# A change to a kernel

A Trainium2 kernel in Tile. Each change is traced through the code before it is run; then its result is given, and at the end why.

## The inputs

From the reference program:

~~~python
D_MODEL = 2048
BATCH = 1
SEQ = 256
DEPTH = 2
N_EVEN = (DEPTH + 1) // 2
N_ODD = DEPTH // 2
BRANCH = D_MODEL // 2
RMS_EPS = 1e-6
NEG = -1e30
GATE_FLOOR = 1e-20
Q_BLOCK = 128
HG_HEADS = 8
HG_DK = BRANCH // HG_HEADS
HG_DV = BRANCH // HG_HEADS
HG_CHUNK = 64
DF_HEADS = 8
DF_DH = BRANCH // (2 * DF_HEADS)
DF_DV = 2 * DF_DH
GD_HEADS = 8
GD_DK = BRANCH // GD_HEADS
GD_DV = BRANCH // GD_HEADS
GD_CONV = 4
GD_CHUNK = 64
SB_HEADS = 8
SB_DH = BRANCH // SB_HEADS
EVEN_IN = 8 * BRANCH
ODD_SIZES = (BRANCH, BRANCH, BRANCH, BRANCH, GD_HEADS, GD_HEADS, BRANCH, BRANCH, BRANCH, BRANCH)
ODD_IN = sum(ODD_SIZES)
kernel_name = 'hybrid_hgrn2_diffattn_gdn_stickbreak'
_drawn_inputs = setup_inputs
def setup_inputs(seed: int = 0) -> dict:
    key = jax.random.key(seed)
    ks = jax.random.split(key, 16)
    f32 = jnp.float32
    def gain(k, shape):
        return 1.0 + 0.02 * jax.random.normal(k, shape, f32)
    x = jax.random.normal(ks[0], (BATCH, SEQ, D_MODEL), f32)
    norm_pre = gain(ks[1], (DEPTH, D_MODEL))
    norm_post = gain(ks[2], (DEPTH, D_MODEL))
    ev_w_in = jax.random.normal(ks[3], (N_EVEN, D_MODEL, EVEN_IN), f32) * D_MODEL ** -0.5
    ev_w_out = jax.random.normal(ks[4], (N_EVEN, 2 * BRANCH, D_MODEL), f32) * (2 * BRANCH) ** -0.5
    hg_lb_logits = 0.5 * jax.random.normal(ks[5], (N_EVEN, BRANCH), f32)
    hg_norm = gain(ks[6], (N_EVEN, HG_DV))
    df_lambda = 0.1 * jax.random.normal(ks[7], (N_EVEN, 4, DF_DH), f32)
    df_norm = gain(ks[8], (N_EVEN, DF_DV))
    od_w_in = jax.random.normal(ks[9], (N_ODD, D_MODEL, ODD_IN), f32) * D_MODEL ** -0.5
    od_w_out = jax.random.normal(ks[10], (N_ODD, 2 * BRANCH, D_MODEL), f32) * (2 * BRANCH) ** -0.5
    gd_conv = jax.random.normal(ks[11], (N_ODD, GD_CONV, 3 * BRANCH), f32) * GD_CONV ** -0.5
    gd_a_log = jnp.log(jax.random.uniform(ks[12], (N_ODD, GD_HEADS), f32, 1.0, 16.0))
    dt = jnp.exp(jax.random.uniform(ks[13], (N_ODD, GD_HEADS), f32, math.log(1e-3), math.log(1e-1)))
    gd_dt_bias = dt + jnp.log(-jnp.expm1(-dt))
    gd_norm = gain(ks[14], (N_ODD, GD_DV))
    return {'x': x, 'norm_pre': norm_pre, 'norm_post': norm_post,
            'ev_w_in': ev_w_in, 'ev_w_out': ev_w_out, 'hg_lb_logits': hg_lb_logits,
            'hg_norm': hg_norm, 'df_lambda': df_lambda, 'df_norm': df_norm,
            'od_w_in': od_w_in, 'od_w_out': od_w_out, 'gd_conv': gd_conv,
            'gd_a_log': gd_a_log, 'gd_dt_bias': gd_dt_bias, 'gd_norm': gd_norm}
def setup_inputs(seed=0):
    import zlib
    import numpy as np
    out = dict(_drawn_inputs(seed))
    spreads = {}
    factors = {}
    for name, (base, spread) in spreads.items():
        noise = np.random.default_rng([zlib.crc32(name.encode()), seed]).standard_normal(out[name].shape)
        drawn = base * np.exp(spread * noise) if base else spread * noise
        out[name] = jnp.asarray(drawn.astype(out[name].dtype))
    for name, factor in factors.items():
        out[name] = (out[name] * factor).astype(out[name].dtype)
    return out
~~~

## The kernel

This version passes the check below. Parts that the changes do not touch are left out, as marked.

~~~python
from contextlib import nullcontext
import itertools
import math
import numpy as np
import concourse.bass as bass
import concourse.tile as tile
from concourse import mybir
from concourse._compat import with_exitstack
from concourse.masks import make_identity
F32 = mybir.dt.float32
F32R = mybir.dt.float32r
U8 = mybir.dt.uint8
AF = mybir.ActivationFunctionType
ALU = mybir.AluOpType
AX = mybir.AxisListType
P = 128
D = 2048
T = 256
NT = T // P
KT = D // P
BR = 1024
H = 8
DH = 128
EPS = 1e-6
FLOOR = 1e-20
SEC, MIX, TMP, RAW, SPL = 10, 7, 5, 3, 6
LEAD, WARM = 4, 11
AHEAD, EVAC, SQP = 500, 500, 600
LAG, TRLAG, LAGV, LAGM, LAGS, FSLAG = 200, 60, 350, 150, 360, 600
CZAHEAD = 110
LEVELS = (1, 2, 4, 8, 16, 32, 64)
FEAT, TOK = (P, 8), (512, 2)
# ... lines 33 to 44 left out
OUT = [(c, *TOK) for c in range(0, D, 512)]
def panel_starts(layout):
    at = itertools.accumulate((D * n for _, n, _ in layout), initial=0)
    return {c: a for (c, _, _), a in zip(layout, at)}
C_PRE = 0
C_LB = C_PRE + 2 * KT
C_GAIN = C_LB + H
C_CONV = C_GAIN + 3
C_ALOG = C_CONV + 4 * 24
C_DTB = C_ALOG + H
C_LAM = C_DTB + H
C_END = C_LAM + 4 * 64
@with_exitstack
def trunk(ctx, tc, x_in, xt_in, small_in, post_in, w_in0, w_out0, w_in1, w_out1, cf_in, cm_in, cx_in, out):
    nc = tc.nc
    cp = ctx.enter_context(tc.tile_pool(name="cp", bufs=1))
    sec = ctx.enter_context(tc.tile_pool(name="sec", bufs=SEC))
    wp = ctx.enter_context(tc.tile_pool(name="wp", bufs=3))
    tp = ctx.enter_context(tc.tile_pool(name="tp", bufs=TMP))
    dp = ctx.enter_context(tc.tile_pool(name="dp", bufs=1, space=bass.MemoryType.DRAM))
    pp = ctx.enter_context(tc.tile_pool(name="pp", bufs=4, space=bass.MemoryType.PSUM))
    pm = ctx.enter_context(tc.tile_pool(name="pm", bufs=4, space=bass.MemoryType.PSUM))
    serial = itertools.count()
    def ins_of(i):
        return i.ins if hasattr(i, "ins") else i
    def half(name):
        return sec.tile([P, 1024], F32, tag="s4", name=name)
    def mid(name):
        return sec.tile([P, 1024], F32, tag="m4", bufs=MIX, name=name)
    def t2(name):
        return tp.tile([P, 512], F32, tag="t2", name=name)
    def bank(name):
        return pm.tile([P, 512], F32, tag="pm", name=name)
    def bank_p(name):
        return pp.tile([P, 512], F32, tag="pp", name=name)
    def b4(m, n=4):
        return m[:, None, :].to_broadcast([P, n, P])
    def cs(a):
        return slice(a * P, (a + 1) * P)
    def r4(v, n=4):
        return v.rearrange("p (a t) -> p a t", a=n)
    def view(v, offset, *dims):
        return bass.AP(v.tensor, v.offset + offset, [list(v.ap[0])] + [list(d) for d in dims])
    def r16(v):
        return v.rearrange("p (c j) -> p c j", c=16)
    def load_x(src, name):
        xs = [[half(f"{name}{tt}{c}") for c in range(2)] for tt in range(NT)]
        for tt in range(NT):
            for c in range(2):
                nc.sync.dma_start(xs[tt][c], src[tt * P : (tt + 1) * P, c * 1024 : (c + 1) * 1024])
        return xs
# ... lines 96 to 98 left out
    def panel_of(w, k0, nk, c0, ncol):
        flat, starts = w
        a = starts[c0] + k0 * P * ncol
        return flat[a : a + P * nk * ncol].rearrange("(p k c) -> p k c", p=P, k=nk)
    nc.scalar.preload_act_table_set("natural_log_exp_and_others")
    sm = cp.tile([P, C_LAM], F32, name="sm")
    xT = [half(f"xT{i}") for i in range(4)]
    ready = {(0, BR + h * P): wp.tile([P, 8, P], F32, tag="raw", bufs=RAW, name=f"rfirst{h}") for h in range(LEAD)}
    before = None
    def at_start(dst, src):
        nonlocal before
        with tc.high_priority(), tc.issue_after(before) if before is not None else nullcontext():
            before = ins_of(nc.sync.dma_start(dst, src))
    def panel_at_start(h, k0, nk):
        at_start(ready[0, BR + h * P][:, k0 : k0 + nk, :], panel_of(w_in0, 0, 8, BR + h * P, P)[:, k0 : k0 + nk, :])
    def xt_at_start(k, n=2):
        at_start(xT[k // 4][:, k % 4 * T : (k % 4 + n) * T], xt_in[:, k * T : (k + n) * T])
# ... lines 116 to 128 left out
    ident = cp.tile([P, P], F32, name="ident")
    make_identity(nc, ident)
    cf = cp.tile([P, 5, P], F32, name="cf")
    upper, ones, negm, pair = (cf[:, i, :] for i in range(4))
    strict, later, below = negm, pair, cf[:, 4, :]
    cm = cp.tile([P, 7, P], U8, name="cm")
    upmask = {m: cm[:, i, :] for i, m in enumerate(LEVELS[1:])}
    apart = cm[:, 6, :]
    def load_constants():
        nc.sync.dma_start(cf[:, :4, :], cf_in[:, : 4 * P].rearrange("p (a b) -> p a b", b=P))
        cm_f = half("cmf")[:, : 7 * P]
        nc.sync.dma_start(cm_f, cm_in)
        nc.gpsimd.tensor_copy(cm, r4(cm_f, 7))
    idle = tp.tile([P, 512], mybir.dt.bfloat16, tag="t2", name="idle")
    nc.vector.memset(idle, 0.0)
    ps = bank("idle")
    for _ in range(WARM):
        nc.tensor.matmul(ps, idle[:, :P], idle, start=True, stop=True)
    xmid = dp.tile([T, D], F32, name="xmid")
    kc = cp.tile([P, 4], F32, name="kc")
# ... lines 149 to 154 left out
    def load_w(w, k0, nk, c0, ncol, name, lead=0, behind=None):
        with nullcontext() if lead == 1 else tc.high_priority(offset=lead or AHEAD):
            raw = wp.tile([P, nk, ncol], F32, tag="raw", bufs=RAW, name=f"r{name}")
            with tc.issue_after(first):
                nc.sync.dma_start(raw, panel_of(w, k0, nk, c0, ncol))
            wh = wp.tile([P, nk, ncol], F32R, tag="wh", bufs=SPL, name=f"h{name}")
            with tc.issue_after(behind) if behind is not None else nullcontext():
                split_w[0] = ins_of(nc.scalar.copy(wh, raw))
            wl = wp.tile([P, nk, ncol], F32R, tag="wl", bufs=SPL, name=f"l{name}")
            nc.vector.tensor_tensor(wl, raw, wh.bitcast(F32), ALU.subtract)
        return wh, wl
    def proj_tok(act, w, c0, ncol, evac, name, late=False, lead=False, behind=None):
        nk = 2
        ps = [bank_p(f"pt{name}_{tt}") for tt in range(NT)]
        def panel(tt, k0, wh, wl):
            for k in range(nk):
                xh, xl = act(k0 + k)
                for i, (a, b) in enumerate(((xh, wh), (xl, wh), (xh, wl))):
                    nc.tensor.matmul(
                        ps[tt][:, :ncol], a[:, cs(tt)], b[:, k, :],
                        start=(k0 + k == 0 and i == 0), stop=(k0 + k == KT - 1 and i == 2),
                    )
        def load(k0):
            return load_w(
                w, k0, nk, c0, ncol, f"{name}_{k0}", CZAHEAD if lead and 4 <= k0 < 8 else 0, behind if k0 >= 6 else None
            )
# ... lines 181 to 198 left out
    def mm_feat(ps, act, k0, nk, wh, wl):
        for k in range(nk):
            nc.tensor.matmul(ps, wh[:, k, :], act(k0 + k, both=True), start=k0 + k == 0, stop=False)
        for k in range(nk):
            nc.tensor.matmul(ps[:, :T], wl[:, k, :], act(k0 + k)[0], start=False, stop=k0 + k == KT - 1)
    def joined(ps, d):
        v = tp.tile([P, T], F32, tag="jn", bufs=2, name=f"jn{next(serial)}")
        nc.scalar.copy(v, ps[:, T:])
        nc.vector.tensor_tensor(d, ps[:, :T], v, ALU.add)
    def proj_feat(act, w, c0, evac, name):
        ps = bank_p(f"pf{name}")
        for k0 in range(0, KT, 8):
            mm_feat(ps, act, k0, 8, *load_w(w, k0, 8, c0, P, f"{name}_{k0}"))
        with tc.high_priority(offset=EVAC):
            evac(ps)
    def act_pair(name):
        v = wp.tile([P, 8, 2, T], F32R, tag="act", bufs=3, name=name)
        return v[:, :, 0, :], v[:, :, 1, :], v.rearrange("p k a t -> p k (a t)")
    def mm(*a, lag=LAG, **k):
        with tc.high_priority(offset=-lag):
            return nc.tensor.matmul(*a, **k)
    def tr(*a, lag=LAG):
        with tc.high_priority(offset=-lag):
            return nc.tensor.transpose(*a)
    def split_rows(pair, j, src, gain, name):
        hi, lo = pair[:2]
        ps = bank(f"tr{name}_{j}")
# ... lines 226 to 235 left out
    def tables():
        nc.scalar.preload_act_table_set("natural_log_exp_and_others")
    def other_table(func, vs, before=None):
        for v in vs:
            with tc.issue_after(before) if before is not None else nullcontext():
                before = ins_of(nc.scalar.activation(v, v, func))
        with tc.high_priority(), tc.issue_after(before):
            tables()
    def rsqrt_small(o, ssq, scale, eps=None):
        n = o.shape[-1]
        t = tp.tile([P, 24], F32, tag="rs", bufs=4, name=f"rs{next(serial)}")
# ... lines 247 to 261 left out
    def pre_gain(layer, k):
        return sm[:, C_PRE + layer * KT + k : C_PRE + layer * KT + k + 1]
    def act_of(pairs):
        def parts(k, both=False):
            v = pairs[k // 8]
            return v[2][:, k % 8, :] if both else (v[0][:, k % 8, :], v[1][:, k % 8, :])
        return parts
    def row_rstd(xs, tt, o, junk):
        st = tp.tile([P, 4], F32, tag="st", bufs=4, name=f"st{next(serial)}")
        for c in range(2):
            nc.scalar.activation(junk(c), xs[tt][c], AF.Square, accum_out=st[:, c : c + 1])
        nc.vector.tensor_tensor(st[:, 2:3], st[:, 0:1], st[:, 1:2], ALU.add)
        rsqrt_small(o, st[:, 2:3], 1.0 / D)
    def split_cols(layer, pairs, xs, d, tt):
        hi, lo = pairs[d // 2][:2]
        ps = bank(f"trh{layer}_{d}{tt}")
# ... lines 278 to 288 left out
    def norm_rows(layer, rs, mm=mm):
        rrow = tp.tile([P, T], F32, tag="rrow", bufs=1, name=f"rrow{layer}")
        ps = bank(f"rrow{layer}")
        ones_r = t2(f"ones{layer}")[:, :P]
        nc.gpsimd.memset(ones_r, 1.0)
        for tt in range(NT):
            dg = t2(f"dg{layer}{tt}")[:, :P]
            nc.vector.tensor_scalar(dg, ident, rs[:, tt : tt + 1], None, op0=ALU.mult)
            mm(ps[:, cs(tt)], ones_r, dg, start=True, stop=True)
        nc.vector.tensor_copy(rrow, ps[:, :T])
        def copy_r(h, ps, d):
            joined(ps, d)
            nc.vector.tensor_tensor(d, d, rrow, ALU.mult)
        return rrow, copy_r
    def head_rms(ps, osb, rms, name, eps=None):
        nc.vector.tensor_copy(osb, ps)
        sq = t2(f"sq{name}")
        nc.scalar.activation(sq, ps, AF.Square)
        ss = tp.tile([P, 24], F32, tag="rs", bufs=4, name=f"ss{name}")[:, :4]
        nc.vector.tensor_reduce(ss, r4(sq), axis=AX.X, op=ALU.add)
        rsqrt_small(rms, ss, 1.0 / DH, eps)
    def gated_mix(o, rms, z, gain, name):
        pair = act_pair(name)
        for hb in range(2):
            for tt in range(NT):
                for a in range(4):
                    s = slice(tt * 512 + a * P, tt * 512 + (a + 1) * P)
                    i = tt * H + hb * 4 + a
                    nc.vector.scalar_tensor_tensor(
# ... lines 318 to 325 left out
    def out_proj(layer, pairs, w, xsrc, after):
# ... lines 327 to 334 left out
        st = [tp.tile([P, 8], F32, tag="yst", bufs=2, name=f"yst{layer}{tt}") for tt in range(NT)]
        for c in range(4):
            def evac(tt, ps, c=c):
                s = slice(c % 2 * 512, c % 2 * 512 + 512)
                jk = t2(f"yj{layer}_{tt}_{c}")
                r = st[tt][:, 5:6]
                with tc.high_priority(offset=AHEAD) if c == 3 else nullcontext():
                    nc.scalar.activation(jk, ps, AF.Square, accum_out=st[tt][:, c : c + 1])
                    if c == 3:
                        nc.vector.tensor_reduce(st[tt][:, 4:5], st[tt][:, 0:4], axis=AX.X, op=ALU.add)
                        last[0] = rsqrt_small(r, st[tt][:, 4:5], 1.0 / D)
                    nc.vector.tensor_tensor(ys[tt][c // 2][:, s], ps, gp[c // 2][:, s], ALU.mult)
                if c < 3:
                    return
                for d in range(4):
                    s = slice(d % 2 * 512, d % 2 * 512 + 512)
                    y, x = ys[tt][d // 2][:, s], xs[tt][d // 2][:, s]
                    nc.vector.scalar_tensor_tensor(x, y, r, x, op0=ALU.mult, op1=ALU.add)
                    after(tt, d, xs)
            proj_tok(act_of(pairs), w, c * 512, 512, evac, f"o{layer}_{c}", late=c == 3)
        return xs, ys, last[0]
    def store_cols(dst, xs, tt, d):
        nc.sync.dma_start(
            dst[tt * P : (tt + 1) * P, d * 512 : (d + 1) * 512], xs[tt][d // 2][:, d % 2 * 512 : d % 2 * 512 + 512]
        )
    def tok_section(act, w, c0, name, row, silu=False):
        dst = [half(f"{name}{c}") for c in range(2)]
        for c in range(2):
            def evac(tt, ps, c=c):
                d = dst[c][:, tt * 512 : (tt + 1) * 512]
                i = nc.scalar.activation(d, ps, AF.Copy, scale=row[:, tt : tt + 1])
                if silu and tt == NT - 1 and c == 1:
                    other_table(AF.Silu, dst, ins_of(i))
            proj_tok(act, w, c0 + c * 512, 512, evac, f"{name}{c}")
        return dst
    def feat_section(act, w, c0, name, evac, after=None, lead=None):
        dst = [half(f"{name}{hb}") for hb in range(2)]
        for h in range(H):
            hb, a = h // 4, h % 4
            d = dst[hb][:, a * T : (a + 1) * T]
            if lead and h < len(lead):
                with tc.high_priority(offset=EVAC):
                    evac(h, lead[h], d)
            else:
                proj_feat(act, w, c0 + h * DH, lambda ps: evac(h, ps, d), f"{name}{h}")
            if after is not None and a == 3:
                after(hb, dst[hb])
        return dst
    def silu_half(hb, d):
        other_table(AF.Silu, [d])
    def gain_col(i):
        return sm[:, C_GAIN + i : C_GAIN + i + 1]
    pairs0 = [act_pair(f"hT0_{i}") for i in range(2)]
    act = act_of(pairs0)
    def split_xt(k):
        (hi, lo, _), v, g = pairs0[k // 8], xT[k // 4][:, k % 4 * T : (k % 4 + 1) * T], pre_gain(0, k)
        nc.scalar.activation(hi[:, k % 8, :], v, AF.Copy, scale=g)
        nc.vector.scalar_tensor_tensor(
            lo[:, k % 8, :], v, g, hi[:, k % 8, :].bitcast(F32), op0=ALU.mult, op1=ALU.subtract
        )
    at_start(sm[:, C_LB:], small_in[:, C_LB:C_LAM])
    lamv = t2("lamv")[:, : 4 * 64]
    at_start(lamv, small_in[:, C_LAM:])
    rs0 = cp.tile([P, NT], F32, name="rs0")
    def square_sums(behind):
        for v in xT:
            with tc.issue_after(behind):
                nc.scalar.activation(v, v, AF.Square)
        a, b = xT[0], xT[2]
        nc.vector.tensor_tensor(a, a, xT[1], ALU.add)
        nc.vector.tensor_tensor(b, b, xT[3], ALU.add)
        nc.vector.tensor_tensor(a, a, b, ALU.add)
        nc.vector.tensor_tensor(a[:, 0:512], a[:, 0:512], a[:, 512:1024], ALU.add)
        nc.vector.tensor_tensor(a[:, 0:T], a[:, 0:T], a[:, T:512], ALU.add)
        def over_rows():
            ps = bank("ssq0")
            for tt in range(NT):
                mm(ps[:, tt : tt + 1], a[:, cs(tt)], one_b, start=True, stop=True, lag=0)
            return ps[:, 0:NT]
        return over_rows
    lead = [(bank_p if i < LEAD else bank)(f"pfhf{i}") for i in range(LEAD + 2)]
    bounds = (8, 8, 11, 14, 16)
    for i in range(LEAD):
        raw = ready[0, BR + i * P]
        wh = wp.tile([P, 8, P], F32R, tag="wh", bufs=SPL, name=f"hlead{i}")
        wl = wp.tile([P, 8, P], F32R, tag="wl", bufs=SPL, name=f"llead{i}")
        for a, b in ((0, 4), (4, 8)) if i == 0 else ((0, 8),):
            if i == 0:
                for k in range(a, b):
                    split_xt(k)
            nc.scalar.copy(wh[:, a:b], raw[:, a:b])
            nc.vector.tensor_tensor(wl[:, a:b], raw[:, a:b], wh[:, a:b].bitcast(F32), ALU.subtract)
        for k in range(bounds[i], bounds[i + 1]):
            split_xt(k)
        mm_feat(lead[i], act, 0, 8, wh, wl)
    for i in range(LEAD):
        wh, wl = load_w(w_in0, 8, 8, BR + i * P, P, f"hf{i}_8", 1)
        if i == 2:
            with tc.high_priority(offset=SQP):
                ssq0 = square_sums(split_w[0])
        mm_feat(lead[i], act, 8, 8, wh, wl)
# ... lines 436 to 443 left out
    lb = cp.tile([P, 4, H], F32, name="lb")
    lg = sm[:, C_LB : C_LB + H]
    nc.vector.tensor_tensor(lb[:, 0, :], lg, lg, ALU.subtract)
    nc.scalar.activation(lb[:, 1, :], lb[:, 0, :], AF.Exp)
    nc.vector.reciprocal(lb[:, 2, :], lb[:, 1, :])
    nc.vector.tensor_tensor(lb[:, 1, :], lb[:, 1, :], lb[:, 2, :], ALU.mult)
    nc.vector.tensor_tensor(lb[:, 0, :], lb[:, 1, :], lb[:, 1, :], ALU.subtract)
    nc.vector.tensor_scalar(lb[:, 1, :], lb[:, 0, :], -1.0, 1.0, op0=ALU.mult, op1=ALU.add)
    nc.vector.tensor_scalar(lb[:, 2, :], lb[:, 0, :], 1.0, None, op0=ALU.subtract)
    lam = cp.tile([P, 8], F32, name="lam")
    lj = r4(t2("lj")[:, :P], 2)
    lv = lamv.rearrange("p (a b d) -> p a b d", a=2, b=2)
    nc.vector.tensor_tensor(lj, lv[:, :, 0, :], lv[:, :, 1, :], ALU.mult)
    nc.vector.tensor_reduce(lam[:, 0:2], lj, axis=AX.X, op=ALU.add)
    nc.scalar.activation(lam[:, 2:4], lam[:, 0:2], AF.Exp)
    lam_init = 0.8 - 0.6 * math.exp(-0.3 * 0)
    nc.vector.tensor_tensor(lam[:, 4:5], lam[:, 3:4], lam[:, 2:3], ALU.subtract)
    nc.vector.tensor_scalar(lam[:, 5:6], lam[:, 4:5], lam_init, None, op0=ALU.subtract)
    nlam = lam[:, 5:6]
    nc.vector.tensor_scalar(lam[:, 6:7], gain_col(1), 1.0 - lam_init, None, op0=ALU.mult)
    df_gain = lam[:, 6:7]
    kf = [half(f"kf{hb}") for hb in range(2)]
    def gate_half(hb, d):
        other_table(AF.Sigmoid, [d])
        for a in range(4):
            h, v = hb * 4 + a, d[:, a * T : (a + 1) * T]
            nc.vector.tensor_scalar(
                kf[hb][:, a * T : (a + 1) * T], v, 1.0, lb[:, 2, h : h + 1], op0=ALU.subtract, op1=ALU.mult
            )
            nc.vector.tensor_scalar(v, v, lb[:, 1, h : h + 1], lb[:, 0, h : h + 1], op0=ALU.mult, op1=ALU.add)
        nc.vector.tensor_scalar(d, d, FLOOR, None, op0=ALU.max)
    gate = feat_section(act, wi, BR, "hf", copy_r, gate_half, lead)
    load_constants()
    scd = [None] * 2
    scx = mid("scx")
    def hg_scores(hb, q4):
# ... lines 480 to 483 left out
        leaf = tp.tile([P, 2, 1024], F32, tag="t8", bufs=2, name=f"kq{hb}_0")
        kz, qz = (pairs(leaf[:, i, :]) for i in range(2))
        kp, q0, fp = pairs(ks), pairs(q4), pairs(f4)
        nc.vector.tensor_tensor(qz[:, :, 1], q0[:, :, 1], fp[:, :, 1], ALU.mult)
        nc.vector.reciprocal(kz[:, :, 1], fp[:, :, 1])
        nc.vector.tensor_tensor(kz[:, :, 1], kz[:, :, 1], kp[:, :, 1], ALU.mult)
        nc.scalar.copy(kz[:, :, 0], kp[:, :, 0])
        nc.scalar.copy(qz[:, :, 0], q0[:, :, 0])
        for t in range(2):
            ps = bank(f"dg{hb}{t}")
            for u in range(4):
                o = cs(t * 4 + u)
                mm(ps[:, cs(u)], leaf[:, 0, o], leaf[:, 1, o], start=True, stop=True)
            nc.vector.tensor_tensor(r4(sc[:, t * 512 : (t + 1) * 512]), r4(ps), b4(pair), ALU.mult)
        both = t2(f"sb{hb}")
        k_at = lambda v, g, w, m: view(v, g * 1024 + w * (2 * m + 1), [8 * m, P // m], [4 * m, 2], [2, m])
        q_at = lambda v, g, w, m: view(v, g * 1024 + (1 - w) + w * 2 * m, [8 * m, P // m], [4 * m, 2], [2, m])
# ... lines 501 to 503 left out
        to1 = lambda v, g, i, d: view(v, g * 1024 + i, [T, 4], [8, 32], [4 + d, 2])
        tots = [t2(f"tot{hb}{i}") for i in range(2)]
        tot, used, old = tots[0], 0, None
        for m in LEVELS:
            if m > 1:
                ps = bank(f"l{hb}_{m}")
                for a in range(4):
                    x = view(old, a * T, [2, P])
                    mm(ps[:, cs(a)], view(old, 1024 + a * T, [2, P]), x, start=True, stop=True, lag=LAGV)
                if m == 2:
                    nc.scalar.copy(both, ps)
                else:
                    nc.vector.copy_predicated(r4(both), b4(upmask[m]), r4(ps))
            nx = tp.tile([P, 2, 1024], F32, tag="t8", bufs=2, name=f"kq{hb}_{m}")
            new = nx.rearrange("p a b -> p (a b)")
            if m == 1:
                for g in range(2):
                    t = 1 - g
                    nc.vector.tensor_tensor(to1(new, g, 0, 1), at1(ks, g, 0), at1(f4, g, 1), ALU.mult)
                    nc.scalar.copy(to1(new, g, 2, 1), at1(ks, g, 1))
                    nc.vector.tensor_tensor(to1(new, g, 3, -1), at1(leaf[:, 1, :], t, 1), at1(f4, t, 0), ALU.mult)
                    nc.vector.tensor_tensor(to1(new, g, 1, -1), at1(q4, t, 0), at1(f4, t, 0), ALU.mult)
                of = lambda w: f4.rearrange("p (h t b w) -> p h t b w", h=4, t=2, w=2)[..., w]
                nc.vector.tensor_tensor(view(tot, 0, [64, 4], [T, 2], [1, 64]), of(0), of(1), ALU.mult)
            elif m < 64:
                n = 512 // m
                of = lambda t, w: view(tot, t * n + w, [4, n // 4], [2, 2], [0, m])
                for g in range(2):
                    t = 1 - g
                    nc.vector.tensor_tensor(k_to(new, g, 0, m), k_at(old, g, 0, m), of(g, 1), ALU.mult)
                    nc.scalar.copy(k_to(new, g, 1, m), k_at(old, g, 1, m))
                    nc.vector.tensor_tensor(q_to(new, g, 1, m), q_at(old, g, 1, m), of(t, 0), ALU.mult)
                    nc.scalar.copy(q_to(new, g, 0, m), q_at(old, g, 0, m))
                nt, used = tots[1][:, used : used + n], used + n
                tw = view(tot, 0, [2, n], [1, 2])
                nc.vector.tensor_tensor(nt, tw[:, :, 0], tw[:, :, 1], ALU.mult)
                tot = nt
            else:
                at = lambda i: view(old, i, [T, 4], [2, m])
                to = lambda i: view(new, i, [P, 4], [1, m])
                of = lambda i: view(tot, i, [2, 4], [0, m])
                nc.vector.tensor_tensor(to(0), at(0), of(1), ALU.mult)
                nc.scalar.copy(to(m), at(2 * m + 1))
                nc.vector.tensor_tensor(to(512 + m), at(2 * m), of(8), ALU.mult)
                nc.scalar.copy(to(512), at(1))
            old = new
        ps = bank(f"hx{hb}")
        for a in range(4):
            mm(ps[:, cs(a)], new[:, cs(a)], new[:, 512 + a * P : 512 + (a + 1) * P], start=True, stop=True)
        nc.vector.tensor_copy(scx[:, hb * 512 : (hb + 1) * 512], ps)
        own = lambda t: view(sc, t * P, [T, 4], [1, P])
        nc.vector.copy_predicated(own(1), b4(apart), r4(both))
        ps = bank(f"tl{hb}")
        for a in range(4):
            tr(ps[:, cs(a)], both[:, cs(a)], ident)
        nc.vector.copy_predicated(own(0), b4(apart), r4(ps))
    feat_section(act, wi, 0, "hq", copy_r, hg_scores)
    vt = tok_section(act, wi, 2 * BR, "hi", rs0)
    oa = [mid(f"oa{hb}") for hb in range(2)]
    rms_a = cp.tile([P, NT * H], F32, name="rms_a")
    for hb in range(2):
        for tt in range(NT):
            ps = bank(f"oa{tt}_{hb}")
            for a in range(4):
                o = ps[:, cs(a)]
                if tt == 1:
                    mm(
                        o, scx[:, hb * 512 + a * P : hb * 512 + (a + 1) * P], vt[hb][:, cs(a)], start=True, stop=False
                    )
                mm(
                    o, scd[hb][:, a * T + tt * P : a * T + (tt + 1) * P],
                    vt[hb][:, tt * 512 + a * P : tt * 512 + (a + 1) * P], start=(tt == 0), stop=True,
                )
            c0 = tt * H + hb * 4
            head_rms(ps, oa[hb][:, tt * 512 : (tt + 1) * 512], rms_a[:, c0 : c0 + 4], f"a{tt}{hb}")
    hz = tok_section(act, wi, 3 * BR, "hz", rs0, silu=True)
    mix_a = gated_mix(oa, rms_a, hz, gain_col(0), "mxa")
    dq = feat_section(act, wi, 4 * BR, "dq", copy_r)
    scale = 64.0 ** -0.5
    wt0 = mid("wt0")
    wt1 = [None] * 2
    def df_scores(hb, k):
        wt1[hb] = mid(f"wt1{hb}")
        for hp in (2 * hb, 2 * hb + 1):
            wtok = [t2(f"wtok{hp}{i}") for i in range(2)]
            for tt in range(NT):
                n = (tt + 1) * P
                s = tp.tile([P, 3, 4], F32, tag="dst", bufs=4, name=f"dst{hp}_{tt}")
                mx, sums, rec = (s[:, i, :] for i in range(3))
                es = []
                pvs = [bank(f"ds{hp}_{tt}{c}")[:, : 2 * n].rearrange("p (i s) -> p i s", i=2) for c in range(2)]
                for i in range(2):
                    for c in range(2):
                        r, o = slice(c * 64, (c + 1) * 64), (hp % 2 * 2 + i) * T
                        mm(
                            pvs[c][:, i, :], dq[hb][r, o + tt * P : o + (tt + 1) * P], k[r, o : o + n],
                            start=True, stop=True,
                        )
                for c, pv in enumerate(pvs):
                    nc.vector.tensor_tensor(pv[:, :, n - P : n], pv[:, :, n - P : n], b4(negm, 2), ALU.add)
                    nc.vector.tensor_reduce(mx[:, 2 * c : 2 * c + 2], pv, axis=AX.X, op=ALU.max)
                    m2 = mx[:, 2 * c : 2 * c + 2]
                    nc.vector.tensor_scalar(m2, m2, -scale, None, op0=ALU.mult)
                    e = t2(f"dfe{hp}_{tt}{c}").rearrange("p (i s) -> p i s", i=2)
                    for i in range(2):
                        j = 2 * c + i
                        nc.scalar.activation(
                            e[:, i, :n], pv[:, i, :], AF.Exp, bias=mx[:, j : j + 1], scale=scale,
                            accum_out=sums[:, j : j + 1],
                        )
                    es.append(e)
                nc.vector.reciprocal(rec, sums)
                nc.vector.tensor_scalar(rec[:, 2:4], rec[:, 2:4], nlam, None, op0=ALU.mult)
                for i in range(2):
                    w, e0 = wtok[i][:, tt * P : tt * P + n], es[0][:, i, :n]
                    nc.scalar.activation(e0, e0, AF.Copy, scale=rec[:, i : i + 1])
                    nc.vector.scalar_tensor_tensor(
                        w, es[1][:, i, :n], rec[:, 2 + i : 3 + i], e0, op0=ALU.mult, op1=ALU.add
                    )
            for i in range(2):
                h = hp * 2 + i
                ps = bank(f"dt{h}")
                for j in range(3):
                    tr(ps[:, cs(j)], wtok[i][:, cs(j)], ident, lag=LAGV)
                nc.scalar.copy(wt0[:, cs(h)], ps[:, 0:P])
                nc.scalar.copy(wt1[hb][:, h % 4 * T : (h % 4 + 1) * T], ps[:, P : 3 * P])
    feat_section(act, wi, 5 * BR, "dk", copy_r, df_scores)
    dv = tok_section(act, wi, 6 * BR, "dv", rs0)
    ob = [mid(f"ob{hb}") for hb in range(2)]
    rms_b = cp.tile([P, NT * H], F32, name="rms_b")
    for hb in range(2):
        for tt in range(NT):
            ps = bank(f"ob{tt}_{hb}")
            for a in range(4):
                o, h = ps[:, cs(a)], hb * 4 + a
                v0, v1 = dv[hb][:, cs(a)], dv[hb][:, 512 + a * P : 512 + (a + 1) * P]
                if tt == 0:
                    mm(o, wt0[:, cs(h)], v0, start=True, stop=True)
                else:
                    mm(o, wt1[hb][:, a * T : a * T + P], v0, start=True, stop=False)
                    mm(o, wt1[hb][:, a * T + P : (a + 1) * T], v1, start=False, stop=True)
            c0 = tt * H + hb * 4
            head_rms(ps, ob[hb][:, tt * 512 : (tt + 1) * 512], rms_b[:, c0 : c0 + 4], f"b{tt}{hb}")
    dz = tok_section(act, wi, 7 * BR, "dz", rs0, silu=True)
    mix_b = gated_mix(ob, rms_b, dz, df_gain, "mxb")
    pairs1, turned = [], []
    def mid_cols(tt, d, xs):
        store_cols(xmid, xs, tt, d)
        if tt == 0 and d % 2 == 0:
            pairs1.append(act_pair(f"hT1_{d // 2}"))
        turned.append(split_cols(1, pairs1, xs, d, tt))
    x1, y1, behind = out_proj(0, (mix_a, mix_b), w_out0, x_in, mid_cols)
    rs1 = cp.tile([P, NT], F32, name="rs1")
    for tt in range(NT):
        with tc.issue_after(turned[5 + 2 * tt]):
            row_rstd(x1, tt, rs1[:, tt : tt + 1], lambda c: y1[tt][c])
    rrow, copy_r = norm_rows(1, rs1)
    act = act_of(pairs1)
    wi = w_in1
    nc.sync.dma_start(cf[:, 2:, :], cf_in[:, 4 * P :].rearrange("p (a b) -> p a b", b=P))
    czt = [half(f"cz{c}") for c in range(2)]
    cab = cp.tile([P, NT, 16], F32, name="cab")
    last_z = [None]
    for c0, n in ((0, 348), (348, 346), (694, 346)):
        def evac_z(tt, ps, c0=c0, n=n):
            for c in range(2):
                lo, hi = max(c0, c * 512), min(c0 + n, (c + 1) * 512)
                if lo < hi:
                    d = tt * 512 - c * 512
                    last_z[0] = ins_of(
                        nc.scalar.activation(
                            czt[c][:, d + lo : d + hi], ps[:, lo - c0 : hi - c0], AF.Copy, scale=rs1[:, tt : tt + 1]
                        )
                    )
            if c0 + n > BR:
                nc.vector.tensor_scalar(cab[:, tt, :], ps[:, BR - c0 : n], rs1[:, tt : tt + 1], None, op0=ALU.mult)
        proj_tok(act, wi, 3 * BR + c0, n, evac_z, f"cz{c0}", lead=not c0, behind=None if c0 else behind)
    other_table(AF.Silu, czt, last_z[0])
    gd = cp.tile([P, 15, NT, H], F32, name="gd")
    dtb = sm[:, None, C_DTB : C_DTB + H].to_broadcast([P, NT, H])
    nc.vector.tensor_tensor(gd[:, 0], cab[:, :, 0:H], dtb, ALU.add)
    nc.scalar.activation(gd[:, 1], gd[:, 0], AF.Abs)
    nc.scalar.activation(gd[:, 1], gd[:, 1], AF.Exp, scale=-1.0)
    nc.scalar.activation(gd[:, 1], gd[:, 1], AF.Ln, bias=one_b)
    nc.vector.scalar_tensor_tensor(gd[:, 0], gd[:, 0], 0.0, gd[:, 1], op0=ALU.max, op1=ALU.add)
    nc.scalar.activation(gd[:, 1, 0, :], sm[:, C_ALOG : C_ALOG + H], AF.Exp)
    nc.vector.scalar_tensor_tensor(
        gd[:, 2], gd[:, 0], -1.0, gd[:, 1, 0:1, :].to_broadcast([P, NT, H]), op0=ALU.mult, op1=ALU.mult
    )
    g8 = gd[:, 2]
    nc.scalar.activation(gd[:, 3], cab[:, :, H : 2 * H], AF.Exp, scale=-1.0)
    nc.vector.tensor_scalar(gd[:, 3], gd[:, 3], 1.0, None, op0=ALU.add)
    nc.vector.reciprocal(gd[:, 4], gd[:, 3])
    beta = gd[:, 4]
    gcd = dp.tile([NT * H, P], F32, name="gcd")
    ps = bank("gc")
    mm(ps[0 : NT * H, P : 2 * P], g8.rearrange("p a h -> p (a h)"), upper, start=True, stop=True)
    mm(ps[:, 0:16], upper, g8.rearrange("p a h -> p (a h)"), start=True, stop=True)
    mm(ps[:, 16:24], ones, g8[:, 0, :], start=True, stop=True)
    gct = t2("gct")[0 : NT * H, 0:P]
    nc.vector.tensor_copy(gct, ps[0 : NT * H, P : 2 * P])
    nc.sync.dma_start(gcd, gct)
    gc = gd[:, 6]
    nc.vector.tensor_copy(gc, ps[:, 0:16].rearrange("p (a h) -> p a h", h=H))
    nc.vector.tensor_tensor(gd[:, 7, 0, :], ps[:, 16:24], gd[:, 6, 0, :], ALU.subtract)
    nc.scalar.activation(gd[:, 7, 0, :], gd[:, 7, 0, :], AF.Exp)
    ekd = gd[:, 7, 0, :]
    nc.scalar.activation(gd[:, 8], gc, AF.Exp)
    egc = gd[:, 8]
    nc.vector.tensor_scalar(gd[:, 5], gc, -1.0, None, op0=ALU.mult)
    ngc = gd[:, 5]
    last_conv = [None]
    def conv_section(sidx, name, after):
        def evac(h, ps, y):
            def tap(j):
                c = C_CONV + j * 24 + sidx * H + h
                return sm[:, c : c + 1]
            v = tp.tile([P, T], F32, tag="cvt", bufs=2, name=f"cv{name}{h}")
            joined(ps, v)
            nc.vector.tensor_tensor(v, v, rrow, ALU.mult)
            last_conv[0] = ins_of(nc.scalar.activation(y, v, AF.Copy, scale=tap(3)))
            for d in (1, 2, 3):
                nc.vector.scalar_tensor_tensor(
                    y[:, d:], v[:, : T - d], tap(3 - d), y[:, d:], op0=ALU.mult, op1=ALU.add
                )
        return feat_section(act, wi, sidx * BR, name, evac, after)
    def squared_norms(hb, y, o, put=None):
        for tt in range(NT):
            ps = bank(f"nt{next(serial)}")
            for a in range(4):
                tr(ps[:, cs(a)], y[:, a * T + tt * P : a * T + (tt + 1) * P], ident)
            jk = t2(f"jk{next(serial)}")
            for a in range(4):
                h = hb * 4 + a
                nc.scalar.activation(jk[:, cs(a)], ps[:, cs(a)], AF.Square, accum_out=o[:, tt, h : h + 1])
            if put is not None and tt == 0:
                put(ps)
    ksq, rk, br, nbr2, nbeg, qeps = (gd[:, i] for i in range(9, 15))
    atn, mT = [None] * 2, [None] * 2
    nl, xm = (tp.tile([P, 2048], F32, tag="t8", bufs=2, name=n) for n in ("nl", "xm"))
    kds = cp.tile([P, 2, 512], F32, name="kds")
    def after_k(hb, k):
        silu_half(hb, k)
        h8 = slice(hb * 4, hb * 4 + 4)
        def put_kd(ps):
            for a in range(4):
                h = hb * 4 + a
                nc.scalar.activation(kds[:, hb, cs(a)], ps[:, cs(a)], AF.Copy, scale=ekd[:, h : h + 1])
        squared_norms(hb, k, ksq, put_kd)
        for tt in range(NT):
# ... lines 754 to 759 left out
        at = atn[hb] = mid(f"atn{hb}")
        for tt in range(NT):
            un = f"{hb}{tt}"
            pb = t2(f"bc{un}")
            nc.sync.dma_start(
                pb.rearrange("p (a t) -> p a t", a=4),
                gcd[None, tt * H + hb * 4 : tt * H + hb * 4 + 4, :].to_broadcast([P, 4, P]),
            )
            dlo, dup = t2(f"dlo{un}"), at[:, tt * 512 : (tt + 1) * 512]
            for a in range(4):
                h = hb * 4 + a
                nc.scalar.activation(dlo[:, cs(a)], pb[:, cs(a)], AF.Relu, bias=ngc[:, tt, h : h + 1])
                nc.scalar.activation(dup[:, cs(a)], pb[:, cs(a)], AF.Relu, bias=gc[:, tt, h : h + 1], scale=-1.0)
            nc.scalar.activation(dlo, dlo, AF.Exp, scale=-1.0)
            nc.scalar.activation(dup, dup, AF.Exp, scale=-1.0)
            nc.gpsimd.tensor_tensor(r4(dup), r4(dup), b4(upper), ALU.mult)
            pk = bank(f"kk{un}")
            for a in range(4):
                s = slice(a * T + tt * P, a * T + (tt + 1) * P)
                mm(pk[:, cs(a)], k[:, s], k[:, s], start=True, stop=True)
            for a in range(4):
# ... lines 781 to 784 left out
    def after_q(hb, q):
        silu_half(hb, q)
        k, at = kn[hb], atn[hb]
        squared_norms(hb, q, qeps)
        h8 = slice(hb * 4, hb * 4 + 4)
        nc.vector.tensor_scalar(qeps[:, :, h8], qeps[:, :, h8], EPS, EPS * DH, op0=ALU.add, op1=ALU.mult)
        for tt in range(NT):
            pq = bank(f"kq{hb}{tt}")
            for a in range(4):
                s = slice(a * T + tt * P, a * T + (tt + 1) * P)
                mm(pq[:, cs(a)], k[:, s], q[:, s], start=True, stop=True)
            s = slice(tt * 512, (tt + 1) * 512)
            nc.vector.tensor_tensor(at[:, s], pq, at[:, s], ALU.mult)
    def gd_inverse():
        gb, xb, pr = mid("gb"), t2("xb"), t2("pr")
        g3, x3, p3 = gb.rearrange("p (j i) -> p j i", i=32), r16(xb), r16(pr)
        nc.sync.dma_start(xb, cx_in)
# ... lines 802 to 804 left out
        for b in range(4):
            r = slice(32 * b, 32 * b + 32)
            nc.vector.transpose(
                gb[r].rearrange("p (j u h) -> p j u h", j=32, u=16),
# ... lines 809 to 811 left out
        for c in range(30, -1, -1):
# ... lines 813 to 816 left out
            )
            nc.vector.tensor_reduce(x3[:, r0:, c], p3[:, :m, :n], axis=AX.X, op=ALU.add)
        for b in range(4):
            r = slice(32 * b, 32 * b + 32)
            nc.vector.transpose(xv[r, b], x3[r].rearrange("p c (u h) -> p c u h", u=16))
    def gd_below():
        for hb in range(2):
            mT[hb] = mid(f"mT{hb}")
            for tt in range(NT):
                o = hb * 1024 + tt * 512
                ps = bank(f"mt{hb}{tt}")
                for a in range(4):
                    s = slice(o + a * P, o + (a + 1) * P)
                    mm(ps[:, cs(a)], nl[:, s], xm[:, s], start=True, stop=True)
                nc.vector.tensor_tensor(r4(mT[hb][:, tt * 512 : (tt + 1) * 512]), r4(ps), b4(below), ALU.mult)
    def gd_solve(hb, tt, r):
        def step(w, v, n):
            ps = bank(f"vn{tt}{hb}_{n}")
            for a in range(4):
                mm(ps[:, cs(a)], w(a), v[:, cs(a)], start=True, stop=True)
            return ps
        o = hb * 1024 + tt * 512
        first = t2(f"dr{tt}{hb}")
        nc.scalar.copy(first, step(lambda a: xm[:, o + a * P : o + (a + 1) * P], r, 0))
        v = first
        for n in range(1, 4):
            ps = step(lambda a: mT[hb][:, tt * 512 + a * P : tt * 512 + (a + 1) * P], v, n)
            v = t2(f"vn{tt}s{hb}_{n}")
            nc.vector.tensor_tensor(v, ps, first, ALU.add)
        return v
    kn = conv_section(1, "ck", after_k)
    with tc.high_priority(offset=-FSLAG):
        gd_inverse()
    so = 4 * BR + 16
    sbs = float(DH) ** -0.5
    def copy_scaled(h, ps, d):
        joined(ps, d)
        nc.vector.scalar_tensor_tensor(d, d, sbs, rrow, op0=ALU.mult, op1=ALU.mult)
# ... lines 855 to 859 left out
    for hb in range(2):
        for tt in range(NT):
            ps = bank(f"vt{hb}{tt}")
            for a in range(4):
                tr(ps[:, cs(a)], vc[hb][:, a * T + tt * P : a * T + (tt + 1) * P], ident, lag=LAGV)
            for a in range(4):
                h = hb * 4 + a
                nc.scalar.activation(
                    bv[hb][:, tt * 512 + a * P : tt * 512 + (a + 1) * P], ps[:, cs(a)], AF.Copy,
                    scale=br[:, tt, h : h + 1],
                )
    gd_below()
    oc = [mid(f"oc{hb}") for hb in range(2)]
    rms_c = cp.tile([P, NT * H], F32, name="rms_c")
    for hb in range(2):
        h0 = hb * 4
        u = lambda tt, a: slice(tt * 512 + a * P, tt * 512 + (a + 1) * P)
        t1 = lambda a: slice(a * T + P, (a + 1) * T)
        vn0 = gd_solve(hb, 0, bv[hb])
        p3 = bank(f"s1{hb}")
        for a in range(4):
            mm(p3[:, cs(a)], kds[:, hb, cs(a)], vn0[:, cs(a)], start=True, stop=True)
        s1 = t2(f"s1s{hb}")
        nc.vector.tensor_copy(s1, p3)
        p2 = bank(f"o0{hb}")
        for a in range(4):
            mm(p2[:, cs(a)], atn[hb][:, u(0, a)], vn0[:, cs(a)], start=True, stop=True)
        head_rms(p2, oc[hb][:, 0:512], rms_c[:, h0 : h0 + 4], f"c0{hb}", qeps[:, 0, h0 : h0 + 4])
        p4 = bank(f"ks{hb}")
        for a in range(4):
            mm(p4[:, cs(a)], kn[hb][:, t1(a)], s1[:, cs(a)], start=True, stop=True)
        r1 = t2(f"r1{hb}")
        for a in range(4):
            nc.vector.scalar_tensor_tensor(
                r1[:, cs(a)], p4[:, cs(a)], nbeg[:, 1, h0 + a : h0 + a + 1], bv[hb][:, 512 + a * P : 512 + (a + 1) * P],
                op0=ALU.mult, op1=ALU.add,
            )
        p5 = bank(f"qs{hb}")
        for a in range(4):
            mm(p5[:, cs(a)], qn[hb][:, t1(a)], s1[:, cs(a)], start=True, stop=True)
        qs = t2(f"qs{hb}")
        for a in range(4):
            nc.scalar.activation(qs[:, cs(a)], p5[:, cs(a)], AF.Copy, scale=egc[:, 1, h0 + a : h0 + a + 1])
        vn1 = gd_solve(hb, 1, r1)
        p7 = bank(f"o1{hb}")
        for a in range(4):
            mm(p7[:, cs(a)], atn[hb][:, u(1, a)], vn1[:, cs(a)], start=True, stop=True)
        nc.vector.tensor_tensor(p7, p7, qs, ALU.add)
        head_rms(p7, oc[hb][:, 512:1024], rms_c[:, H + h0 : H + h0 + 4], f"c1{hb}", qeps[:, 1, h0 : h0 + 4])
    mix_c = gated_mix(oc, rms_c, czt, gain_col(2), "mxc")
    ad = [None] * 2
    ax = mid("ax")
    def sb_scores(hb, kh):
        ad[hb] = mid(f"ad{hb}")
        for h in range(4 * hb, 4 * hb + 4):
            a = h % 4
            q, k = sqf[hb][:, a * T : (a + 1) * T], kh[:, a * T : (a + 1) * T]
            ps = bank(f"szz{h}")
            for i, (si, ti) in enumerate(((0, 0), (1, 1), (0, 1))):
                mm(ps[:, cs(i)], k[:, cs(si)], q[:, cs(ti)], start=True, stop=True)
            z = ps[:, : 3 * P]
            l, r = t2(f"sbl{h}")[:, : 3 * P], t2(f"sbr{h}")[:, : 3 * P]
            nc.scalar.activation(l, z, AF.Abs)
            nc.scalar.activation(l, l, AF.Exp, scale=-1.0)
            nc.scalar.activation(l, l, AF.Ln, bias=one_b)
            nc.vector.scalar_tensor_tensor(l, z, 0.0, l, op0=ALU.min, op1=ALU.subtract)
# ... lines 926 to 940 left out
    for hp in range(4):
        ps = bank(f"svo{hp}")
# ... lines 943 to 951 left out
    def gate_d(hb, z):
        silu_half(hb, z)
        nc.vector.tensor_tensor(z, z, od[hb], ALU.mult)
        hi, lo = (v[:, hb * 4 : hb * 4 + 4, :] for v in mix_d[:2])
        nc.scalar.copy(hi, r4(z))
        nc.vector.tensor_tensor(lo, r4(z), hi.bitcast(F32), ALU.subtract)
# ... lines 958 to 965 left out
    negm = np.where(i[None, :] <= i[:, None], 0.0, -1e30).astype(f)
# ... lines 967 to 978 left out
def kernel(**inputs):
# ... lines 980 to 982 left out
    def cols(a, n):
        return a.reshape(n, P).T
    def rows(a):
        return np.broadcast_to(a.reshape(1, -1), (P, a.size))
# ... lines 987 to 1003 left out
    def panels(w, layout):
        parts = [
            w[:, c : c + n].reshape(KT // nk, nk, P, n).transpose(0, 2, 1, 3).reshape(-1) for c, n, nk in layout
        ]
        return np.concatenate(parts)
# ... lines 1009 to 1024 left out
    for name, a in data:
        a = np.ascontiguousarray(a)
        arrays[f"in_{name}"] = a
        aps.append(nc.dram_tensor(f"in_{name}", a.shape, mybir.dt.from_np(a.dtype), kind="ExternalInput").ap())
    o = nc.dram_tensor("out_0", (T, D), F32, kind="ExternalOutput").ap()
# ... lines 1030 to 1034 left out
~~~

## The check

Each version is built for the chip and then run in the instruction-level simulator with its race detector on. The run must end, and the outputs must be finite and agree with the reference within bounds. A version can fail by a data race, a semaphore race, a deadlock, NaN or inf, wrong values, a read of memory that it has not written, or a refusal by the build. The simulator fills memory that was never written with NaN and refuses most reads of bytes that still belong to an earlier tile. Tile gives a tile its slot at its first write; tiles of one tag take their slots in the order in which the code first writes them, while other ready work may be reordered; a deadlock over slots is found when the kernel is built. The race detector takes semaphore waits and drains, with what follows from them, as order. Queue order serves between TensorE's matmuls and transposes, except in the row-tile case below; on another engine it does not order a compute instruction's write after an earlier compute instruction's read, whatever the distance. It also counts as data races, when nothing orders them, two engines on one PSUM bank and 32-partition quadrant, reads included; two matmuls from different row tiles of one tiling mode into one bank and quadrant; and two Pool instructions in which different Q7 cores both read or both write the same 16 partitions, the cores being counted from each operand's start partition. A wait on an engine's compute instruction covers its earlier compute instructions. Most reads of SBUF or PSUM bytes last written under another tensor's name are refused, padding included.

## Change 1, to the kernel above

~~~diff
--- before.py
+++ after.py
@@ -586,39 +586,44 @@
         wt1[hb] = mid(f"wt1{hb}")
         for hp in (2 * hb, 2 * hb + 1):
             wtok = [t2(f"wtok{hp}{i}") for i in range(2)]
-            for tt in range(NT):
+            stats = [
+                [tp.tile([P, 4], F32, tag=f"dst{j}", bufs=4, name=f"dst{j}{hp}_{tt}") for j in range(3)]
+                for tt in range(NT)
+            ]
+            groups = []
+            for tt, heads in ((0, (0, 1)), (1, (0,)), (1, (1,))):
                 n = (tt + 1) * P
-                s = tp.tile([P, 3, 4], F32, tag="dst", bufs=4, name=f"dst{hp}_{tt}")
-                mx, sums, rec = (s[:, i, :] for i in range(3))
-                es = []
-                pvs = [bank(f"ds{hp}_{tt}{c}")[:, : 2 * n].rearrange("p (i s) -> p i s", i=2) for c in range(2)]
-                for i in range(2):
+                pv = bank(f"ds{hp}_{tt}{heads[0]}").rearrange("p (j s) -> p j s", s=n)
+                groups.append((tt, heads, pv))
+                for i in heads:
                     for c in range(2):
                         r, o = slice(c * 64, (c + 1) * 64), (hp % 2 * 2 + i) * T
                         mm(
-                            pvs[c][:, i, :], dq[hb][r, o + tt * P : o + (tt + 1) * P], k[r, o : o + n],
-                            start=True, stop=True,
+                            pv[:, 2 * (i - heads[0]) + c, :], dq[hb][r, o + tt * P : o + (tt + 1) * P],
+                            k[r, o : o + n], start=True, stop=True, lag=LAGV,
                         )
-                for c, pv in enumerate(pvs):
-                    nc.vector.tensor_tensor(pv[:, :, n - P : n], pv[:, :, n - P : n], b4(negm, 2), ALU.add)
-                    nc.vector.tensor_reduce(mx[:, 2 * c : 2 * c + 2], pv, axis=AX.X, op=ALU.max)
-                    m2 = mx[:, 2 * c : 2 * c + 2]
-                    nc.vector.tensor_scalar(m2, m2, -scale, None, op0=ALU.mult)
-                    e = t2(f"dfe{hp}_{tt}{c}").rearrange("p (i s) -> p i s", i=2)
-                    for i in range(2):
-                        j = 2 * c + i
-                        nc.scalar.activation(
-                            e[:, i, :n], pv[:, i, :], AF.Exp, bias=mx[:, j : j + 1], scale=scale,
-                            accum_out=sums[:, j : j + 1],
-                        )
-                    es.append(e)
+            for tt, heads, pv in groups:
+                n, m = (tt + 1) * P, 2 * len(heads)
+                j0 = 2 * heads[0]
+                mx, sums, rec = (v[:, j0 : j0 + m] for v in stats[tt])
+                nc.vector.tensor_tensor(pv[:, :, n - P : n], pv[:, :, n - P : n], b4(negm, m), ALU.add)
+                nc.vector.tensor_reduce(mx, pv, axis=AX.X, op=ALU.max)
+                nc.vector.tensor_scalar(mx, mx, -scale, None, op0=ALU.mult)
+                e = t2(f"dfe{hp}_{tt}{j0}").rearrange("p (j s) -> p j s", s=n)
+                for j in range(m):
+                    nc.scalar.activation(
+                        e[:, j, :], pv[:, j, :], AF.Exp, bias=mx[:, j : j + 1], scale=scale,
+                        accum_out=sums[:, j : j + 1],
+                    )
                 nc.vector.reciprocal(rec, sums)
-                nc.vector.tensor_scalar(rec[:, 2:4], rec[:, 2:4], nlam, None, op0=ALU.mult)
-                for i in range(2):
-                    w, e0 = wtok[i][:, tt * P : tt * P + n], es[0][:, i, :n]
-                    nc.scalar.activation(e0, e0, AF.Copy, scale=rec[:, i : i + 1])
+                second = rec.rearrange("p (i c) -> p i c", c=2)[:, :, 1]
+                nc.vector.tensor_scalar(second, second, nlam, None, op0=ALU.mult)
+                for i in heads:
+                    j = 2 * (i - heads[0])
+                    w, e0 = wtok[i][:, tt * P : tt * P + n], e[:, j, :]
+                    nc.scalar.activation(e0, e0, AF.Copy, scale=rec[:, j : j + 1])
                     nc.vector.scalar_tensor_tensor(
-                        w, es[1][:, i, :n], rec[:, 2 + i : 3 + i], e0, op0=ALU.mult, op1=ALU.add
+                        w, e[:, j + 1, :], rec[:, j + 1 : j + 2], e0, op0=ALU.mult, op1=ALU.add
                     )
             for i in range(2):
                 h = hp * 2 + i
~~~

### Trace

1. The diff is one hunk, inside `df_scores`.
- `stats`: the tile `s` [P,3,4] of tag "dst" becomes three [P,4] tiles per `tt`, tags "dst0", "dst1", "dst2", `bufs=4`.
- Groups: the loop over `tt` becomes three groups, (0,(0,1)), (1,(0,)), (1,(1,)), with one "pm" bank each, viewed as `p j s` with `s=n`. Before, each `tt` had two banks, one per `c`.
- Matmuls: the output moves from `pvs[c][:, i, :]` to `pv[:, 2*(i-heads[0]) + c, :]`. The lag goes from LAG (200) to LAGV (350). All eight matmuls are written before the softmax work.
- Softmax: mask, max, exp and reciprocal run per group, with one "t2" tile `e` per group. `second` is a stride-2 view of `rec`.
- Combine: the indices into `e` and `rec` change from `2c+i` to `2(i-heads[0])+c`.

2. Shapes. A bank is [P,512] fp32.
- Group 0: n=128, `pv` is [P,4,128], m=4, j0=0.
- Group 1: n=256, `pv` is [P,2,256], m=2, j0=0.
- Group 2: n=256, `pv` is [P,2,256], m=2, j0=2.
Is the whole of `pv` written before `tensor_reduce(mx, pv, ...)` reads it? Group 0 writes slots 0..3 for (i,c) = (0,0), (0,1), (1,0), (1,1): 4×128 = 512 columns. Groups 1 and 2 write slots 0 and 1: 2×256 = 512. Every column read has been written, and no output exceeds 512 columns or leaves its bank.

3. Partitions of the matmul operands. `r = slice(c*64, (c+1)*64)`, the stationary operand is `dq[hb][r, o+tt*P : o+(tt+1)*P]` and the moving one is `k[r, o:o+n]`.
- c=0: both operands start at SBUF partition 0 and span 64 partitions.
- c=1: both start at partition 64 and span 64.
The Trainium skill, "TensorE: Matmul & The Clock Gate", states that the row of a matmul's tile position comes from the operands' start partition, and that matmuls in distinct row groups run concurrently. So c=0 and c=1 are two row tiles of the same mode: K=64, M=128. The stationary free size is 128, so each output covers PSUM partitions 0..127, all four quadrants.

4. Which banks did those row tiles write before the change? `pvs = [bank(f"ds{hp}_{tt}{c}") ... for c in range(2)]` and the output `pvs[c][:, i, :]`. Row tile 0 always wrote `pvs[0]`, row tile 64 always wrote `pvs[1]`. These are two tiles alive together, each a whole bank, so no bank received both row tiles.

5. Which banks do they write now? First trip, hb=0, hp=0, group 0, tile `ds0_00`:
- i=0, c=0: rows 0..63, o=0, columns 0..127.
- i=0, c=1: rows 64..127, o=0, columns 128..255.
- i=1, c=0: rows 0..63, o=256, columns 256..383.
- i=1, c=1: rows 64..127, o=256, columns 384..511.
Group 1, tile `ds0_10`: c=0 writes columns 0..255, c=1 writes 256..511. Group 2, tile `ds0_11`: the same split with o=256. A middle trip, hp=1, has o=512 and 768; the last, hb=1, hp=3, group 2, has o=768 with `dq[1][r, 896:1024]` and `k[r, 768:1024]`, in bounds. In all 12 groups (4 values of hp × 3) one bank receives both row tiles on all four quadrants.

6. Does anything order c=1 after c=0? Both are TensorE instructions. They write disjoint columns, and neither reads the other's output. No line between them waits or drains; `mm` only sets `tc.high_priority(offset=-lag)`. Their inputs `dq[hb]` and `k` are produced earlier, so waits on those producers say nothing about completion of the c=0 matmul. The later `nc.vector.tensor_tensor(pv...)` waits for both, which orders the reader and not the two writers. What remains between them is queue order. The Trainium skill, "PSUM — Partial Sum Buffer", states that different row tiles cannot access one bank at the same time, that software must synchronize them, and that two such writes into one bank and quadrant raise the collision error; disjoint columns of the same bank and quadrant do not avoid a collision. The check's rule matches: queue order serves between TensorE instructions except across row tiles, and two matmuls from different row tiles of one mode into one bank and quadrant count as a data race. Finding: `ds0_00` slot 0 against slot 1 is such a pair, and other matmuls scheduled between them would add only more queue order.

7. Accumulation bits. Every score matmul has `start=True, stop=True`. Each clears the bank's written-bits and overwrites its own columns; earlier columns keep their data and no matmul accumulates onto them. Values survive, and the VectorE mask add does not depend on the bits.

8. Can a slot deadlock stop the build first?
- "pm", 4 slots: three score banks per hp, first written in code order, then `dt{h}` twice. `dt` for i=0 needs `wtok[0]` complete, which needs groups 0 and 1; for i=1 groups 0 and 2. A score bank is freed after its exps, which need only its `e` tile and stats. Three alive against two per `tt` before, within 4.
- "t2", 5 slots: first writes in code order are e(g0), wtok0, wtok1, e(g1), e(g2). e(g0) is freed by group 0's last `scalar_tensor_tensor`. Without any release that is five tiles; the old code held wtok0, wtok1 and two `e` at once, four. The new minimum is three: both `wtok` and one `e`. The demand has fallen.
- "dst0..2": two tiles per hp per tag against 4 slots, each released within its hp. No cycle appears. The growth in SBUF is some hundred bytes per partition at most; the total cannot be formed from the printed lines.

9. Stats reads. For tt=1, group 1 uses columns 0:2 and group 2 columns 2:4 of the same tiles. `mx` is written by `tensor_reduce`, `sums` by `accum_out` for j in range(m), `rec` by `reciprocal(rec, sums)`, each over the slice read afterwards. Nothing unwritten is read.

10. Arithmetic. Slot j = 2(i−heads[0])+c. `second` picks c=1: columns 1 and 3 in group 0, column 1 in the others, fp32 in SBUF on VectorE, scaled by `nlam`. The combine gives `e[j]*rec[j] + e[j+1]*rec[j+1]`, first map plus −λ times second, as before. The mask `b4(negm, m)` covers the last 128 columns of each slot, with one PSUM input only. `wtok[i]` gets columns 0:128 for tt=0 and 128:384 for tt=1, the 384 that the three transposes read.

11. Engines on one bank. VectorE masks and reduces `pv`, then ScalarE's exp reads it with `bias=mx`, which depends on the reduce. That dependency separates the two engines on each bank.

12. Weighing. Shapes, indices, values and slot counts hold. One fault stands: the K=64 matmuls from partitions 0 and 64 now share a bank and every quadrant with only queue order between them, on every schedule, first at `ds0_00`. A build refusal for space or slots is possible but unsupported by the counts above. The run should stop with a data race, a PSUM bank conflict across row tiles.

Verdict before the run: it fails with a data race (chance of passing: 4 in 100).

### Result

The version failed with a data race.

~~~text
PsumBankConflict: PSUM bank conflict (core 0): PE WRITE(ds0_00_2628) and the earlier PE WRITE(ds0_00_2628) both use PSUM bank 6, partitions 0-31, and nothing orders them: the earlier instruction is PE instruction #1637 and engine PE is only synchronized with PE instructions through #1566. PSUM collision: two Tensor Engine matmuls from different row tiles (stationary operands at SBUF partitions 0 and 64, tiling mode 64x128) write the same PSUM bank quadrant (partitions 0-127 and 0-127) without ordering. The PE array runs different row tiles of one tiling mode concurrently; on trn2 this is NRT error 1004 (PSUM_COLLISION) at 4 or more fp32 columns per matmul and silently wrong sums at 1-2 columns.
Prior Instruction I-2629 :  PE Matmult out=[dt.float32@ds0_00_2628_set:[[512, 128], [1, 128]]] in=[dt.float32@dk0_2421_set:[[1024, 64], [1, 128]], dt.float32@dq0_2026_set:[[1024, 64], [1, 128]]] start_tensor_calc=True stop_tensor_calc=True tile_size=(64, 128) tile_position=(0, 0) 
Current Instruction I-2630 :  PE Matmult out=[dt.float32@ds0_00_2628_set+128:[[512, 128], [1, 128]]] in=[dt.float32@dk0_2421_set+65536:[[1024, 64], [1, 128]], dt.float32@dq0_2026_set+65536:[[1024, 64], [1, 128]]] start_tensor_calc=True stop_tensor_calc=True tile_size=(64, 128) tile_position=(64, 0) 
~~~

## Trying a fix

Step 6 found it: instructions I-2629 and I-2630, row tiles at SBUF partitions 0 and 64 in mode 64x128, write columns 0 and 128 on of `ds0_00_2628`, PSUM bank 6, with queue order only. Each bank must receive a single `c`.

~~~diff
--- before.py
+++ after.py
@@ -591,27 +591,33 @@
                 for tt in range(NT)
             ]
+            banks = [[bank(f"ds{hp}_{tt}{c}") for c in range(2)] for tt in range(NT)]
             groups = []
             for tt, heads in ((0, (0, 1)), (1, (0,)), (1, (1,))):
                 n = (tt + 1) * P
-                pv = bank(f"ds{hp}_{tt}{heads[0]}").rearrange("p (j s) -> p j s", s=n)
-                groups.append((tt, heads, pv))
+                cols = slice(heads[0] * n, (heads[0] + len(heads)) * n)
+                pvs = [v[:, cols].rearrange("p (i s) -> p i s", s=n) for v in banks[tt]]
+                groups.append((tt, heads, pvs))
                 for i in heads:
                     for c in range(2):
                         r, o = slice(c * 64, (c + 1) * 64), (hp % 2 * 2 + i) * T
                         mm(
-                            pv[:, 2 * (i - heads[0]) + c, :], dq[hb][r, o + tt * P : o + (tt + 1) * P],
+                            pvs[c][:, i - heads[0], :], dq[hb][r, o + tt * P : o + (tt + 1) * P],
                             k[r, o : o + n], start=True, stop=True, lag=LAGV,
                         )
-            for tt, heads, pv in groups:
+            for tt, heads, pvs in groups:
                 n, m = (tt + 1) * P, 2 * len(heads)
                 j0 = 2 * heads[0]
                 mx, sums, rec = (v[:, j0 : j0 + m] for v in stats[tt])
-                nc.vector.tensor_tensor(pv[:, :, n - P : n], pv[:, :, n - P : n], b4(negm, m), ALU.add)
-                nc.vector.tensor_reduce(mx, pv, axis=AX.X, op=ALU.max)
+                for c, pv in enumerate(pvs):
+                    nc.vector.tensor_tensor(
+                        pv[:, :, n - P : n], pv[:, :, n - P : n], b4(negm, len(heads)), ALU.add
+                    )
+                    mc = mx.rearrange("p (i c) -> p i c", c=2)[:, :, c]
+                    nc.vector.tensor_reduce(mc, pv, axis=AX.X, op=ALU.max)
                 nc.vector.tensor_scalar(mx, mx, -scale, None, op0=ALU.mult)
                 e = t2(f"dfe{hp}_{tt}{j0}").rearrange("p (j s) -> p j s", s=n)
                 for j in range(m):
                     nc.scalar.activation(
-                        e[:, j, :], pv[:, j, :], AF.Exp, bias=mx[:, j : j + 1], scale=scale,
+                        e[:, j, :], pvs[j % 2][:, j // 2, :], AF.Exp, bias=mx[:, j : j + 1], scale=scale,
                         accum_out=sums[:, j : j + 1],
                     )
~~~

Each bank now takes matmuls from one row tile only, while the groups, the early matmuls and the joint `e` tiles stay. The risk is four score banks per `hp`, exactly the four slots of "pm"; their release needs no later bank, so no cycle is seen. Groups 1 and 2 share two banks, where Tile must order VectorE against ScalarE. A build refusal over space or slots stays possible but less likely than a pass. Chance of passing: 84 in 100.

The patched version passed the check.

The pass bears out giving each row tile its own banks; the patched version was not run on a chip. The patch cures the fault. "Each bank must receive a single `c`" is too strong: a semaphore wait between the row tiles would also separate them. The patch gives up the change's one bank per group: four score banks per `hp`, not three, with mask and max per bank, and groups 1 and 2 sharing two banks.

## Why change 1 failed

The deciding rule is in the Trainium skill, "PSUM — Partial Sum Buffer": different row tiles cannot use one bank at the same time, and software must synchronize them. Before the change, the output `pvs[c][:, i, :]` gave each row tile its own bank.

The fault would also count on a chip (not run): the message gives error 1004 on trn2 at 4 or more fp32 columns per matmul, and these write 128 and 256.

The trace in hindsight. Steps 5 and 6 decided it.

Step 6 goes too far in saying that other matmuls between the two would add only queue order, and so does step 12 with "on every schedule". A matmul between them would order the pair if it waited on another engine's instruction that had itself waited on the first matmul or on a later TensorE instruction. The message shows no such order in this run: TensorE was synchronized with itself only through #1566, before #1637.

Step 8 left the SBUF total unformed, and step 12 kept a build refusal open. The run reached the simulator, so neither space nor a slot deadlock stopped the build. The failing run left the values of steps 7, 9 and 10 open. The patched version keeps the slots of `e`, `sums` and `rec` and the stride-2 `second`, and its pass bears these out.

To carry over. When a change moves matmul outputs between PSUM banks, list for each bank and quadrant the start partition of every writer's operands. Matmuls from different row tiles of one tiling mode, here K=64 from partitions 0 and 64, must not meet in one bank and quadrant unless a semaphore wait or a drain orders them. Disjoint columns and `start=True, stop=True` do not replace that order.
